# A change to a kernel

A Trainium2 kernel in raw Bass. Each change is traced through the code before it is run; then its result is given, and at the end why.

## The inputs

From the reference program:

~~~python
D_MODEL = 1024
BATCH = 1
SEQ = 512
DEPTH = 1
D_MIX = D_MODEL
D_LRU = D_MIX // 2
LRU_BLOCKS = 8
LRU_BLOCK = D_LRU // LRU_BLOCKS
CONV_WIDTH = 4
LRU_C = 8.0
N_HEADS = 8
N_KV_HEADS = 2
GQA_GROUP = N_HEADS // N_KV_HEADS
HEAD_DIM = (D_MIX - D_LRU) // N_HEADS
D_ATTN = N_HEADS * HEAD_DIM
WINDOW = 128
BLOCK_Q = 128
D_FF = 2816
RMS_EPS = 1e-6
D_IN = 2 * D_LRU + (N_HEADS + 2 * N_KV_HEADS) * HEAD_DIM
MASK_VALUE = -1e30
DEPTH_2 = 2
GRID_W = 64
CTX_LEN = 256
N_MIXERS = 4
D_FF_2 = -(-8 * D_MODEL // (3 * 256)) * 256
DEEPNORM_ALPHA = (2 * DEPTH_2) ** 0.25
DEEPNORM_BETA = (8 * DEPTH_2) ** -0.25
LN_EPS = 1e-5
ROPE_BASE = 10000.0
CHUNK = 64
NEG_INF = -1e30
RET_HEADS = 4
RET_DK = D_MODEL // RET_HEADS
RET_DV = 2 * RET_DK
NA_HEADS = 16
NA_DH = D_MODEL // NA_HEADS
NA_WIN_ROWS = 8
NA_WIN_COLS = 16
NA_QBLOCK_W = 16
NA_BAND_W = NA_QBLOCK_W + NA_WIN_COLS
MLA_HEADS = 16
MLA_NOPE = 64
MLA_ROPE = 32
MLA_V = 64
MLA_Q_LORA = 512
MLA_KV_LORA = 256
MLA_QBLOCK = 128
def setup_inputs(seed=0):
    out = dict(first_inputs(seed))
    for name, value in second_inputs(seed + 1).items():
        if name != "x":
            out[name + "_2"] = value
    return out
def setup_inputs(seed=0):
    import zlib
    import numpy as np
    out = dict(_drawn_inputs(seed))
    spreads = {}
    factors = {'b_rg': 23.322,
     'b_ig': 8.0,
     'ffn2_post_g': 3.373,
     'ada_b_2': 5.858,
     'ln_g_2': 2.856,
     'ln_b_2': 2.764,
     'na_rpb_2': 64.0}
    for name, (base, spread) in spreads.items():
        noise = np.random.default_rng([zlib.crc32(name.encode()), seed]).standard_normal(out[name].shape)
        drawn = base * np.exp(spread * noise) if base else spread * noise
        out[name] = __import__('jax').numpy.asarray(drawn.astype(out[name].dtype))
    for name, factor in factors.items():
        out[name] = (out[name] * factor).astype(out[name].dtype)
    return out
~~~

## The kernel

This version passes the check below. Parts that the changes do not touch are left out, as marked.

~~~python
import itertools
import math
import numpy as np
from collections import deque
from contextlib import ExitStack
import concourse.bass as bass
from concourse import mybir
ALU = mybir.AluOpType
ACT = mybir.ActivationFunctionType
F32 = mybir.dt.float32
F32R = mybir.dt.float32r
P = 128
# ... lines 13 to 15 left out
DC = D // P
FC = 2816 // P
SLOT = 1024
NR = 3
NH = 4
PARTS1 = (6, 8, 8)
PARTS2 = (3, 3, 4, 4, 4, 4)
# ... lines 23 to 27 left out
SEG2 = ((0, 512), (512, 256))
SUB1 = ((0, 256), (256, 256))
SUB2 = ((512, 256), (0, 256), (256, 256))
SUB3 = ((0, 256), (256, 256), (512, 256))
ACC = 12560
LAST_SQ = 6656
GATE = 4608
COND, ADA_OUT = 6656, 8704
# ... lines 36 to 42 stand in the diff
    ("hid", 3072), ("hid", 3456), ("hid", 7168), ("hid", 7552)] + [("m", 6656 + 384 * i) for i in (19, 20, 5, 6, 15, 16, 17, 18, 7, 8, 9, 10)]
PARAMS = [
    ("ffn1_pre_g", 8), ("ffn1_post_g", 8), ("mix_pre_g", 8), ("conv_w", 16), ("conv_b", 4),
    ("b_rg", 4), ("b_ig", 4), ("lam", 4), ("g_mix", 8), ("mix_post_g", 8),
# ... lines 47 to 57 left out
NTT, NVV, NSA, NBM, NZERO, NMSK, NSM = 4096, 5120, 9728, 10752, 12288, 13696, 14900
# ... lines 59 to 90 left out
        for it, piece in self.order:
# ... lines 92 to 95 left out
    def wait_ge(self, name, key):
        if not self.board.real:
            return
        s = self.board[name]
        v = s.when[key]
        if self.passed.get(name, 0) < v:
            self.passed[name] = v
            self.engine.wait_ge(s.sem, v)
def insort(some, x):
    lo, hi = 0, len(some)
    while lo < hi:
# ... lines 107 to 109 left out
        else:
            hi = mid
# ... lines 112 to 123 left out
        self.then, self.due, self.at, self.done = [], LATE, 0.0, False
# ... lines 125 to 133 left out
class Plan(dict):
# ... lines 135 to 141 left out
    def wait_ge(self, name, key):
        own = self.made.get((name, key))
        self.waits.append(own if own and own.engine == self.engine else (name, key))
    def play(self, part, items):
        for it in items:
# ... lines 147 to 184 left out
        it, piece = self.here
# ... lines 186 to 192 left out
        it = op.item
# ... lines 194 to 198 left out
    def arrange(self):
        every = [op for some in self.ops.values() for op in some]
        blocks, families = [], {}
        for some in self.ops.values():
            before = {}
            for op in some:
                last = blocks[-1] if blocks else None
# ... lines 206 to 225 left out
        after = {id(a): b for some in self.ops.values() for a, b in zip(some, some[1:])}
# ... lines 227 to 253 left out
        return op.done or op in block or op.engine not in (block[0].engine, "tensor", "sync") and all(self.coming(x, block) for x in op.takes_of)
# ... lines 255 to 258 left out
    def run(self, families):
        heads = {engine: [] for engine in self.ops}
        doing, order = {engine: [] for engine in self.ops}, {engine: [] for engine in self.ops}
        free, table, landed = dict.fromkeys(self.ops, 0.0), None, 0.0
# ... lines 263 to 313 left out
def schedule(known=()):
    items, weights = [], []
    owner, turn, chains = {}, {}, {}
    slots, ra, gate_slot = {}, {"a": 0, "b": 0}, {}
    lows, adds = [], []
    ready_x, acc_read = {}, {}
    where, low, closing, closed, spare = {}, {}, set(), {}, []
    state = {"coming": 0, "pair": None, "hid_free": [], "misc_free": [], "h_free": [], "acc_free": [], "held": None, "begin": True}
    bank6 = (0, 1, 2, 3, 4, 5)
    def put(kind, **kw):
        items.append(Work(kind=kind, id=len(items), **kw))
        return items[-1]
    def bank(some=bank6):
# ... lines 327 to 329 left out
    def seat(b, signal, key):
        before = owner.get(b, [])
        owner[b] = [(signal, key)]
        return before
# ... lines 334 to 341 left out
    def free(keys, *events):
        for k in keys:
            slots[k] = list(events)
    def step(s):
        wait = next(chains[s][1], None)
        if wait is None:
# ... lines 348 to 364 left out
    def pair(src1, src2):
        pid = len(weights)
        weights.extend(((pid, (src1, src2)), q) for q in QUADS)
# ... lines 368 to 393 left out
    def assign_half(slot, after):
        j = take_coming()
        where[j] = slot
        (pid, srcs), q = known[j]
        low[j] = "lo_dve"
        if q == "A11":
            for which in range(2):
# ... lines 401 to 410 stand in the diff
        if chains or state["begin"] or state["held"] is not None:
            low[j] = "lo_dve"
        else:
            turn["low"] = turn.get("low", 0) + 1
            low[j] = ("lo_dve", "lo_pool")[turn["low"] % 2]
        put("prep", j=j, slot=slot, after=after, lo=low[j], q="")
        lows.append(j)
        split(0 if state["held"] is None else 1)
# ... lines 419 to 430 left out
        slot = where[j]
# ... lines 432 to 435 left out
        elif slot in closing:
# ... lines 437 to 442 left out
    def columns(specs, segs, batch=1, banks=None, between=None):
        last = None
        for i in range(0, len(specs), batch):
            some = specs[i:i + batch]
            held = [block(sp[0], sp[1]) for sp in some]
            for si, (t0, n) in enumerate(segs):
                for (_, _, nk, src, outs), j in zip(some, held):
                    for base, emptier, post in outs:
                        force_tokens(t0, n)
                        ready(j)
                        b = bank(banks) if banks else bank()
                        g = put("mm", w=j, slot=where[j], lo=low[j], base=base, nk=nk, src=src, t0=t0, n=n, bank=b, po=0,
                                before=seat(b, emptier, len(items)))
                        last = ("ps", g.id)
                        tick(nk * (n + 32) / 800)
                        post(g)
                    if si == len(segs) - 1:
                        over(j, *last)
            if between:
                for _ in some:
                    between()
        return last
# ... lines 465 to 482 left out
    def by_steps(specs, segs, banks=(), seats=None):
# ... lines 484 to 519 left out
    def rows(*a, **kw):
        for _ in rows_by_group(*a, **kw):
            pass
    def rows_by_group(srcs, ver, after, key, dest, order=(4, 5, 0, 1, 2, 3), pairs=False, banks=(), early=0, low_dest=None):
        held = [block(s, (SLOT,)) for s in srcs]
        banks, late = list(banks), []
        size = 2 if pairs else 1
        for i in range(0, 6, size):
# ... lines 528 to 532 left out
            last = i + size == 6
# ... lines 534 to 545 left out
            for g in late:
                put("rows_split" if low_dest else "rows_copy", g=g.id, bank=g.bank, after=after, key=(key, g.tt), dst=dest(g.tt),
                    low=low_dest and low_dest(g.tt))
            late = []
            if not (early and i + 1 == early):
                yield
    def sum_add(inst, s, c, tile, ready, square, after=(), late=False):
        it = dict(inst=inst, s=s, c=c, tile=tile, ready=ready, square=square, after=list(after), off=0, keys=[])
# ... lines 554 to 577 left out
    def root(inst, s, eps, b, before):
# ... lines 579 to 582 left out
        off, after, keys = tmp("b", 256)
# ... lines 584 to 629 left out
        before = seat(b, "ln_t", (inst, 7, s))
# ... lines 631 to 638 left out
        before = []
# ... lines 640 to 675 left out
    def ffn(f, gu, dn, parts, segs, subs, ends, ver, down, scaled, between=None, first=6, whole=1, steps=together, begun=None, per=48, ahead=None, halves=None):
        pitch = 512 if len(segs) == 1 else 768
        c0 = 0
        over_hid = state["hid_free"]
        gates = {i: state["misc_free"] for i in range(4)}
        places = sum(2 * size - (first + 4 if pi == 0 else 4) for pi, size in enumerate(parts)) + DC * (len(parts) - 1)
        done = itertools.count()
        def spread():
# ... lines 684 to 686 left out
        for pi, size in enumerate(parts):
            def gate_post(k, pi=pi):
                def post(g):
# ... lines 690 to 694 left out
                    put("gate", f=f, key=(f, pi, k, g.t0), g=g.id, bank=g.bank, po=g.po, t0=g.t0, n=g.n, slot=i % 4,
                        after=gates[i % 4], scaled=bool(scaled))
                    gates[i % 4] = [("drain_dve", ("up", f, pi, k, g.t0))]
                    gate_slot[f, pi, k, g.t0] = i % 4
                return post
            def up_post(k, pi=pi, over_hid=over_hid):
                def post(g):
                    off, after, keys = tmp("b", g.n)
                    put("up", f=f, key=(f, pi, k, g.t0), g=g.id, bank=g.bank, po=g.po, t0=g.t0, n=g.n, k=k, pitch=pitch,
                        slot=gate_slot[f, pi, k, g.t0], off=off, after=after, over=over_hid, scaled=bool(scaled),
                        turned=f == "f3" and pi == len(parts) - 1 and g.n == 512,
                        los=[(f, pi, k, s) for s in range(g.t0 // 256, (g.t0 + g.n) // 256)])
                    put("up_lo", f=f, t0=g.t0, n=g.n, k=k, pitch=pitch, off=off,
                        los=[(f, pi, k, s) for s in range(g.t0 // 256, (g.t0 + g.n) // 256)])
                    free(keys, ("hid_lo", (f, pi, k, g.t0 // 256)))
                return post
            specs = []
            for k in range(size):
                specs.append(((gu, c0 + k), (SLOT,), DC, ("h", ver), [(0, "drain_dve" if scaled else "drain_act", gate_post(k))]))
                specs.append(((gu, FC + c0 + k), (SLOT,), DC, ("h", ver), [(0, "drain_dve", up_post(k))]))
            if pi == 0:
                steps(specs[:first], subs)
                specs = specs[first:]
                if begun:
                    begun()
                if halves:
                    token_sums(f, ver, halves, over_hid + gates[0] + closed[9] + closed[10])
            if halves and specs:
                last_h = seven_products(f, ver, gu, [(pi, k, c0 + k) for k in range(size - len(specs) // 2, size)], halves, gates, over_hid, pitch,
                                        pi == len(parts) - 1)
            elif specs:
                columns(specs[:-4], segs, between=spread)
                last_h = columns(specs[-4:], segs)
            post = lambda j, pi=pi: lambda g: down(pi)[1](pi, j, g)
            if pi == len(parts) - 1 and size < 8:
                specs = [((dn, (j, j + 1), c0, size), (2, size * P), size, ("hid", f, pi, pitch),
                          [(0, down(pi)[0], post(j)), (size * P, down(pi)[0], post(j + 1))]) for j in range(0, DC, 2)]
            else:
                specs = [((dn, j, c0, size), (size * P,), size, ("hid", f, pi, pitch), [(0, down(pi)[0], post(j))]) for j in range(DC)]
            if pi == len(parts) - 1:
                if halves:
                    back_to_slots(halves)
                    state["acc_free"] = [last_h]
                    state["misc_free"] = state["misc_free"] + [last_h]
                if ahead:
                    ahead()
                state["h_free"] = [last_h]
                if whole:
                    columns(specs[:whole], segs)
                last = columns(specs[whole:], ends, batch=len(specs) - whole if whole else 4)
            else:
                last = columns(specs, segs, between=spread)
            over_hid = [last]
            c0 += size
        state["hid_free"] = over_hid
        state["misc_free"] = state["misc_free"] + [e for i in range(4) for e in gates[i]]
    def token_sums(f, ver, n, after):
        for t0 in (512, 0, 256):
            force_tokens(t0, 256)
        after = after + [("ps", ("root", "l00v", s)) for s in range(3)]
        for c in range(DC // 2):
            put("t_full", f=f, ver=ver, c=c, n=n, after=after)
            put("t_add", f=f, c=c, n=n)
            put("t_hi", f=f, c=c, n=n, after=after)
            put("t_lo", f=f, c=c, n=n)
        read = [("ps", max(it.id for it in items if it.kind == "group"))]
        for c in range(DC // 2):
            put("t4_full", f=f, ver=ver, c=c, n=n)
            put("t4_hi", f=f, c=c, n=n, after=read)
            put("t4_lo", f=f, c=c, n=n, after=read)
        for i in range(6):
            slots["w", i] = [e for ab, o in (("a", 0), ("b", 1024)) for k in range(4) if o + k * 256 < i * n + n and o + k * 256 + 256 > i * n
                             for e in slots.get((ab, k), [])]
# ... lines 768 to 774 left out
    def seven_products(f, ver, gu, blocks, n, gates, over_hid, pitch, turned):
        for pi, k, c in blocks:
            key = (f, pi, k)
            ops = pair((gu, c), (gu, FC + c))
            banks = {"P1": bank(), "P2": bank(), "P5": bank()}
            banks.update(P6=banks["P1"], P7=banks["P1"], P4=banks["P1"], P3=banks["P5"])
            ids = {}
            def product(name, q, x, before):
                j = ops[q]
                ready(j)
                g = put("seven", w=j, slot=where[j], lo=low[j], name=name, f=f, ver=ver, x=x, n=n, bank=banks[name],
                        first=name in ("P1", "P2", "P5"), before=before)
                ids[name] = g.id
                tick(4 * (n + 32) / 800)
                over(j, "ps", g.id)
            def snap(name):
                off, after, keys = wide()
                put("snap", key=(*key, name), g=ids[name], bank=banks[name], n=n, off=off, after=after)
                return off, keys
            def gate_slot():
                i = turn.get("gate", 0)
                turn["gate"] = i + 1
                return i % 4
            def add(name, copied, off, g, out, after=()):
                put("seven_add", key=(*key, name), off=off, g=ids[g], bank=banks[g], n=n, out=out, after=list(after), snap=(*key, copied))
            def up(half, gate, source):
                off, after, keys = wide()
                los = [(f, pi, k, s) for s in ((0,), (1, 2))[half]]
# ... lines 803 to 836 stand in the diff
            def post_(pi, j, g):
                put("down_f", f=f, pi=pi, j=j, g=g.id, bank=g.bank, po=g.po, t0=g.t0, n=g.n, after=state["misc_free"],
                    f_before=[(f, pi - 1, j, s) for s in range(g.t0 // 256, (g.t0 + g.n) // 256)],
                    fs=[(f, pi, j, s) for s in range(g.t0 // 256, (g.t0 + g.n) // 256)])
# ... lines 841 to 845 left out
        ffn(f, gu, dn, PARTS1, SEG1, SUB1, SUB1, ver, down, True, between, **kw)
    def gated(inst, layer, g, last, chain, x_first):
# ... lines 848 to 858 left out
    def first_mixer():
        pro, over_hid = state["misc_free"], state["hid_free"]
# ... lines 861 to 872 left out
        def whole(spec, b=7):
            state["h_free"] = [columns([spec], SEG1, banks=(b,))]
        def v_turn(h, b):
            put("v_turn", h=h, bank=b, before=seat(b, "drain_act", ("v_turn", h)))
        w_free = {0: pro, 1: pro, 2: pro, 3: over_hid, 4: [("att_ps", ("turn", 1, 0))], 5: over_hid, 7: [("att_ps", ("turn", 2, 1))]}
        def scores(n):
            before = [seat(2 * kv, "drain_dve", ("att", 2 * n + kv)) + seat(2 * kv + 1, "drain_dve", ("att", 2 * n + kv)) for kv in range(2)]
# ... lines 880 to 885 left out
        def turn_weights(i, banks=(4, 5)):
            KT = 1 if i < 2 else 2
            put("att_turn", i=i, KT=KT, banks=banks, before=[seat(banks[kt], "drain_act", ("att", i, kt)) for kt in range(KT)],
                after=pro if i < 2 else [("att_ps", ("out", i - 2))])
        def attend(n):
            before = seat(6, "drain_dve", ("att_o", n, 1))
            for kv in range(2):
                put("att_out", i=2 * n + kv, n=n, kv=kv, KT=1 if n == 0 else 2, before=before if kv == 0 else [], after=pro)
        def gates(c):
            for gi in range(2):
                b = bank((0, 1, 2, 3))
                put("lru_gate", c=c, gi=gi, bank=b, before=seat(b, "drain_act", ("lru_gate", c, gi)))
# ... lines 898 to 902 left out
        def root_sums(inst, s, b, ks, root=True):
# ... lines 904 to 922 left out
        between = {1: lambda: v_turn(0, 6), 4: lambda: scores(0), 7: lambda: scores(1), 9: lambda: probs(0)}
# ... lines 924 to 1066 left out
    def retention():
# ... lines 1068 to 1100 left out
        def attend(h):
            lows = []
            for what, t0, i in order:
                n, at, kt, last = (512, 256)[t0 == 512], place[t0, i], keys[t0][i], i == len(keys[t0]) - 1
                if what == "s":
                    b = score_bank[t0, i]
                    if at[1] == 0:
                        taken = ov["p"][at[0]]
# ... lines 1109 to 1128 left out
        def finish(h, t0, n):
# ... lines 1130 to 1133 left out
            put("ret_finish", h=h, t0=t0, n=n, bank=b, before=seat(b, "drain_act", ("ret_rs", h, t0)), offs=[v[0] for v in t[t0]], after=rs_after)
            put("ret_recip", h=h, t0=t0, n=n)
        def gates(h):
# ... lines 1137 to 1154 left out
            return columns([(("ret_g", h * 4 + c), (SLOT,), DC, ("h", 4), [(0, "drain_act", lambda g, c=c: post(g, c))]) for c in range(4)],
                           SEG2[::-1] if h == n_head - 1 else SEG2)
        v_rows(0)
        pro = state["misc_free"]
        put("ret_setup", after=pro)
        ov.update(oc=pro, p=[pro, pro, pro], st=pro, sg={0: pro, 512: pro})
# ... lines 1161 to 1184 left out
    def neighbourhood():
        pro = state["misc_free"]
        ov = {"v": pro}
        vslot = lambda tt: tt if tt < 4 else tt + 3
# ... lines 1189 to 1196 left out
        o_specs = [(("na_o", j), (SLOT,), DC, ("yn",), [(0, "drain_dve", o_post(j))]) for j in range(DC)]
        o_steps = by_steps(o_specs[:4], SUB1, (6, 7))
        def closing():
            state["acc_free"] = [("drain_dve", ("na_s", 1, 15, hd)) for hd in range(2)] + [("bm", (1, 3, 2, 1)), ("d_misc", "mask2")]
        for half in range(2):
            if half == 0:
                rows([("na_v", 0, blk) for blk in range(4)], 6, pro, ("na_v", 0), lambda tt: NVV + vslot(tt) * 512, (0, 1, 2, 3, 4, 5), True)
            else:
                for _ in v_rows:
                    pass
            if half == 0:
                late = pro + [("ps", ("root", "l01v", 2))]
                put("na_setup", after=late)
                for k in range(6):
                    weights_free[k] = pro if k < 2 else [e for ab in "ab" for i in range(4) for e in slots.get((ab, i), [])]
                for k in range(4):
                    turned_free[k] = [("h_hi", (6, 7, 2))] if k < 2 else pro
                    strip_free[k] = late
                for k in range(6):
                    bias_free[k] = late
            def taken(pair):
                return [("na_ps", ("s", (pair - 2) // 4, (pair - 2) % 4 * 4 + 3, 1))] if pair > 1 else pro + closed[7] + closed[8]
            def queries(pair):
                half, c = divmod(pair, 4)
                post = lambda g: put("na_q", half=half, c=c, g=g.id, bank=g.bank, after=taken(pair))
                columns([(("na_qk", pair), (SLOT,), DC, ("h", 6), [(0, "drain_dve", post)])], SEG1, banks=(6, 7))
            def keys(pair):
                half, c = divmod(pair, 4)
                post = lambda g: put("na_k", half=half, c=c, g=g.id, bank=g.bank, t0=g.t0, n=g.n, after=taken(pair))
                state["h_free"] = [columns([(("na_qk", 8 + pair), (SLOT,), DC, ("h", 6), [(0, "drain_dve", post)])], SEG2, banks=(6, 7))]
# ... lines 1227 to 1233 left out
            def scores(p, half=half):
                c, b = divmod(p, 4)
                at = [p % 3 * 2 + hd for hd in range(2)]
                put("na_scores", half=half, p=p, c=c, b=b, at=at, after=[weights_free[k] for k in at],
                    before=[seat(hd, "drain_dve", ("na_s", half, p, hd)) for hd in range(2)])
# ... lines 1239 to 1242 left out
            def turn_weights(p, half=half):
                at, to = [p % 3 * 2 + hd for hd in range(2)], [p % 2 * 2 + hd for hd in range(2)]
                put("na_turn", half=half, p=p, at=at, to=to, after=[turned_free[k] for k in to],
                    before=[seat(2 + hd, "drain_act", ("na_t", half, p, hd)) for hd in range(2)])
                for hd in range(2):
                    weights_free[at[hd]] = [("na_ps", ("t", half, p, hd))]
            def attend(p, half=half):
                c, b = divmod(p, 4)
                to = [p % 2 * 2 + hd for hd in range(2)]
                before = [seat(4 + hd, "drain_dve", ("na_yh", half, c, hd)) if b == 0 else [] for hd in range(2)]
# ... lines 1253 to 1310 left out
        free([(ab, i) for ab in "ab" for i in range(4)], ("na_ps", ("t", 1, 15, 1)))
# ... lines 1312 to 1314 left out
        last = columns(o_specs[4:], SUB1, batch=4)
# ... lines 1316 to 1329 left out
        for slot in (4, 5, 6):
# ... lines 1331 to 1337 left out
    def ada_or_context(due):
        only_ada(due)
        c = next(context, None) if ada["n"] >= 48 and all(s in closed for s in (4, 5, 6)) else None
        if c is not None:
            put("ctx_load", c=c, after=closed[6])
            mod_send(c, 2, [(f"d_xc{c}", 0)], closed[4] + closed[5])
    first_ffn("f2", 3, "gu2", "dn2", "ffn2_post_g",
              lambda j, s: ("x_sum", ("nm", j, s)),
              lambda c, s: mod_send(c, s, [("x_sum", ("nf2", c, s))], state["h_free"]), ada_or_context,
              whole=0, begun=lambda: closing.update((4, 5, 6)))
    retention()
    chain3 = lambda s: layer_norm_chain(s, "l01", 1, lambda c, s: [("drain_dve", ("l01", 5, c, s))], after_ln("l01", 6, 1, 1, 0), s < 2)
    g3 = gated("l01", 0, 5, 5, chain3, lambda j, s: [("x_out", ("l00", j, s))])
    def values_ahead():
        for slot in (7, 8):
            give(slot, [("drain_dve", ("l01", 0, 7, s)) for s in range(2)])
    ffn("f3", "gu3", "dn3", PARTS2, SEG2, SUB2, SUB3, 5, lambda pi: ("drain_dve", g3), None, whole=0, ahead=values_ahead, halves=384)
    neighbourhood()
    def store(c, s):
        put("store", c=c, s=s)
    chain4 = lambda s: layer_norm_chain(s, "l11", 3, lambda c, s: [("drain_dve", ("l11", 2, c, s))], store, False)
    g4 = gated("l11", 1, 5, 2, chain4, lambda j, s: [("x_out", ("l10", j, s))])
    ffn("f4", "gu4", "dn4", PARTS1, SEG1, SUB1, SUB1, 7, lambda pi: ("drain_dve", g4), None)
    force_tokens(0, 512)
# ... lines 1362 to 1364 left out
    loads, preps, raws = [], {}, {}
    for it in items:
        if it.kind in ("ada", "load") or it.kind == "prep" and not it.q:
            it["raw"] = len(loads)
# ... lines 1369 to 1378 stand in the diff
            else:
                it["src"], it["shape"] = weights[it.j]
            preps[it.j] = it
        if it.kind == "prep_lo":
            it.update(preps[it.j], kind="prep_lo")
    return items, loads
class Tiles:
# ... lines 1386 to 1420 left out
    def block(self, part, slot, n):
# ... lines 1422 to 1424 left out
            return self.weight(part, slot, 0, n)
        if slot > 6:
            c0 = (slot - 7) * 4 + part * 2
            return self.XW[:, :].rearrange("p (c t) -> p c t", t=768)[:, c0:c0 + n // 512, 0:512]
# ... lines 1429 to 1436 stand in the diff
        if name == "T4":
            return self.h(part, c, n, n)
        where, o = PIECES[c * 6 + SUMS.index(name) * 2 + part]
        return (self.MW if where == "m" else self.HID)[:, o:o + n]
    def full(self, name, c, n):
        where, o = PIECES[24 + c % 2 if name == "T4" else c * 6 + SUMS.index(name) * 2 + 1]
        return (self.M if where == "m" else self.LRU)[:, o:o + n]
    def token_parts(self, it, part, t):
        if not it.turned:
# ... lines 1446 to 1551 left out
def halves(t0, n):
# ... lines 1553 to 1559 left out
def sync_program(e, w, S, m, dram, items, loads):
# ... lines 1561 to 1564 left out
    def ring(upto):
        while loaded[0] < min(upto, len(loads)):
            r = loaded[0]
            loaded[0] += 1
            if r >= NR:
                old = loads[r - NR]
# ... lines 1571 to 1607 left out
        elif it.kind in ("prep", "ada", "load"):
# ... lines 1609 to 1655 left out
def tensor_program(e, w, S, m, items):
    def products(out, whi, wlo, xhi, xlo, first, last, shared=False):
# ... lines 1658 to 1728 left out
    def rows(it):
        k, j = it.k, it.w
        w.wait_ge(it.lo, j)
        o = k % 2 * 512
        for g in it.groups:
            wait_h(it.ver, k, g.tt * P, P)
            if k == 0:
                wait_all(g.before)
            done = products(m.PS[:, g.bank, :], m.h(0, k, g.tt * P, P), m.h(1, k, g.tt * P, P),
                            m.weight(0, it.slot, o, 512), m.weight(1, it.slot, o, 512), k == 0, k == 7)
            if k == 7:
                done.then_inc(*S["ps"].of(g.id))
        if it.last and k % 2 == 1 and k < 7:
            done.then_inc(*S["used"].of(j))
# ... lines 1743 to 1758 left out
        e.matmul(out, m.one1024, m.acc(it.s, 7), start=True, stop=True).then_inc(*S["ps"].of(("mean", it.inst, it.s)))
# ... lines 1760 to 1820 left out
    def att_out(it):
# ... lines 1822 to 1824 left out
        for kt in range(it.KT):
            tt = it.n - (it.KT - 1) + kt
# ... lines 1827 to 1912 left out
def scalar_program(e, w, S, m, items):
# ... lines 1914 to 1938 left out
    def snap(it):
        w.wait_ge("ps", it.g)
        wait_all(it.after)
        e.copy(m.tmp(it.off, it.n), m.PS[:, it.bank, 0:it.n]).then_inc(*S["snap"].of(it.key))
    def seven_silu(it):
# ... lines 1944 to 1947 left out
        key, t = it.key[:3], m.tmp(it.off, it.n)
# ... lines 1949 to 1966 left out
        key = (it.inst, it.s, it.c)
# ... lines 1968 to 1991 left out
        e.activation(m.tmp(it.off, 256), x, ACT.Identity, scale=scale, bias=bias).then_inc(*S["h_full"].of((4, it.c, it.s)))
# ... lines 1993 to 2005 left out
        e.activation(m.tmp(it.uoff, 256), t, ACT.Identity, scale=scale, bias=bias).then_inc(*S["h_full"].of((it.ver, it.c, it.s)))
# ... lines 2007 to 2027 left out
    def up(it):
        w.wait_ge("drain_dve", it.g)
        wait_all(it.over)
        e.copy(m.hid(0, it.k, it.pitch, it.t0, it.n), m.tmp(it.off, it.n)).then_inc(*S["hid_hi"].of(it.los[0]))
# ... lines 2032 to 2212 left out
def vector_program(e, w, S, m, items):
# ... lines 2214 to 2220 left out
    def prep_lo(it):
        j = it.j
        if j in HALVED:
            for half in range(2):
# ... lines 2225 to 2227 left out
                w.wait_ge("hi", (j, half))
                e.tensor_tensor(m.WLO[:, it.slot, some], m.RAW[:, j, some], m.WHI[:, it.slot, some], ALU.subtract).then_inc(
                    *S["lo_dve"].of((j, half), j))
        elif it.lo == "lo_dve":
            n = 512 if it.q else math.prod(it.shape)
            if it.q[:1] == "S":
                w.wait_ge("wadd", (it.pid, it.q))
            else:
                w.wait_ge(f"d_ring{it.raw % NR}", it.raw)
            w.wait_ge("hi", j)
            e.tensor_tensor(m.block(1, it.slot, n), m.raw(it), m.block(0, it.slot, n), ALU.subtract).then_inc(*S["lo_dve"].of(j))
    def wadd(it):
        r1, r2 = it.raws
        q11, q12, q21, q22, s2 = m.quad(r1, "A11"), m.quad(r1, "A12"), m.quad(r2, "A21"), m.quad(r2, "A22"), m.quad(r1, "S2")
        if it.q == "S3":
            w.wait_ge(f"d_ring{r2 % NR}", r2)
            w.wait_ge("hi", it.pid)
            w.wait_ge("lo_dve", it.pid)
            done = e.tensor_tensor(q11, q11, q21, ALU.subtract)
        elif it.q == "S1":
            w.wait_ge("wadd", (it.pid, "S3"))
            done = e.tensor_tensor(q21, q21, q22, ALU.add)
        elif it.q == "S2":
            w.wait_ge("wadd", (it.pid, "S3"))
            wait_all(it.taken)
# ... lines 2253 to 2261 stand in the diff
        out = m.at(GATE + it.out * 512, it.n) if it.out is not None else t
        w.wait_ge("ps", it.g)
        w.wait_ge("snap", it.snap)
        wait_all(it.after)
        e.tensor_tensor(out, t, m.PS[:, it.bank, 0:it.n], ALU.add).then_inc(*S["drain_dve"].of(it.key))
    def seven_up(it):
        s, t = m.at(GATE + it.slot * 512, it.n), m.tmp(it.off, it.n)
        if it.source is None:
# ... lines 2270 to 2273 left out
        else:
            w.wait_ge("drain_dve", (*it.key[:3], "C22"))
            w.wait_ge("silu", (*it.key[:3], "C12"))
            wait_all(it.after)
            done = e.tensor_tensor(t, s, m.tmp(it.source, it.n), ALU.mult)
        done.then_inc(*S["drain_dve"].of((*it.key[:3], "up", it.key[3])))
    def seven_lo(it):
        key, t = it.key[:3], m.tmp(it.off, it.n)
        w.wait_ge("hid_hi", (*key, "half", it.key[3]))
        for (out, src), (hi, _) in zip(m.token_parts(it, 1, t), m.token_parts(it, 0, t)):
            done = e.tensor_tensor(out, src, hi, ALU.subtract)
        done.then_inc(*S["hid_lo"].of((*key, "half", it.key[3]), *it.los))
    def t_full(it):
        n = it.n
        wait_all(it.after)
        for t, c, t0 in (("T1", it.c, 0), ("T3", it.c, n), ("T2", it.c + 4, n)):
            for s in halves(t0, n):
                w.wait_ge("h_lo", (it.ver, c, s))
            e.tensor_tensor(m.full(t, it.c, n), m.h(0, c, t0, n), m.h(1, c, t0, n), ALU.add).then_inc(*S["t_sum"].of((it.f, t, it.c)))
    def t4_full(it):
# ... lines 2294 to 2296 left out
        for s in halves(0, n):
            w.wait_ge("h_lo", (it.ver, it.c + 4, s))
        e.tensor_tensor(full, m.h(0, it.c + 4, 0, n), m.h(1, it.c + 4, 0, n), ALU.add).then_inc(*S["t_sum"].of((it.f, "T4", it.c)))
        for part in range(2):
            w.wait_ge("t_lo", (it.f, "T2", it.c))
            w.wait_ge("t_sum", (it.f, "T4", it.c) if part == 0 else (it.f, "T4 hi", it.c))
            done = e.tensor_tensor(full, full, m.turned("T2", part, it.c, n), ALU.subtract)
            done.then_inc(*(S["t_full"].of((it.f, "T4", it.c)) if part else S["t_sum"].of((it.f, "T4 hi", it.c))))
    def t4_lo(it):
        w.wait_ge("t_hi", (it.f, "T4", it.c))
        wait_all(it.after)
        e.tensor_tensor(m.turned("T4", 1, it.c, it.n), m.full("T4", it.c, it.n), m.turned("T4", 0, it.c, it.n), ALU.subtract).then_inc(
            *S["t_lo"].of((it.f, "T4", it.c)))
    def t_add(it):
        f11, f12, f22 = (m.full(t, it.c, it.n) for t in SUMS)
        w.wait_ge("t_sum", (it.f, "T2", it.c))
        e.tensor_tensor(f11, f12, f11, ALU.subtract).then_inc(*S["t_full"].of((it.f, "T1", it.c)))
        w.wait_ge("t_full", (it.f, "T1", it.c))
        e.tensor_tensor(f12, f22, f12, ALU.subtract).then_inc(*S["t_full"].of((it.f, "T3", it.c)))
        w.wait_ge("t_full", (it.f, "T3", it.c))
        e.tensor_tensor(f22, f22, f11, ALU.subtract).then_inc(*S["t_full"].of((it.f, "T2", it.c)))
    def t_lo(it):
        for i, t in enumerate(SUMS):
# ... lines 2320 to 2322 left out
            if t == "T1":
                w.wait_ge("t_full", (it.f, "T2", it.c))
            e.tensor_tensor(m.turned(t, 1, it.c, it.n), m.full(t, it.c, it.n), m.turned(t, 0, it.c, it.n), ALU.subtract).then_inc(
                *S["t_lo"].of((it.f, t, it.c)))
    def sums(it):
        if it.c < 2:
            return
        acc, key = m.acc(it.s, it.c), (it.inst, it.s, it.c)
        old = acc
# ... lines 2332 to 2335 left out
        else:
            old = m.x(it.c - 2, it.s * 256, 256, it.inst)
# ... lines 2338 to 2372 left out
    def rms_send(it):
        hi, lo = m.h(0, it.c, it.s * 256, 256), m.h(1, it.c, it.s * 256, 256)
# ... lines 2375 to 2414 left out
    def ada_add(it):
        layer = it.layer
        w.wait_ge("ada", (layer, 47, 1))
        for who in range(2):
# ... lines 2419 to 2421 left out
            for g in (1, 4):
                v = m.mod(layer, who, g, 0, 8)
                e.tensor_scalar(v, v, 1.0, None, ALU.add).then_inc(*S["mod"].of((layer, "one", who), (layer, "last")))
            w.wait_ge("mod", (layer, "one", who))
            for idx, (lay, wh, ln, g) in enumerate(BEHIND):
                if (lay, wh) == (layer, who):
# ... lines 2428 to 2431 left out
                    e.tensor_tensor(v, v, m.mod(layer, who, g, 0, 8), ALU.add).then_inc(*S["mod"].of((layer, "last")))
# ... lines 2433 to 2439 left out
            e.tensor_tensor(s, m.ps(it), m.rs(it.t0, it.n), ALU.mult).then_inc(*S["drain_dve"].of(it.g))
    def up(it):
        s, t = m.at(GATE + it.slot * 512, it.n), m.tmp(it.off, it.n)
        w.wait_ge("ps", it.g)
        if it.scaled:
            w.wait_ge("gate_pool", (it.f, *it.los[0][1:3], it.t0))
        else:
            w.wait_ge("drain_act", ("gate", it.f, *it.los[0][1:3], it.t0))
        wait_all(it.after)
        out, ps = t, m.ps(it)
        if it.turned:
            out, s, ps = t.rearrange("p (c r) -> p c r", r=8), s.rearrange("p (r c) -> p c r", c=64), ps.rearrange("p (r c) -> p c r", c=64)
        e.tensor_tensor(out, s, ps, ALU.mult).then_inc(
            *S["drain_dve"].of(it.g, ("up", it.f, *it.los[0][1:3], it.t0)))
    def up_lo(it):
        t = m.tmp(it.off, it.n)
        w.wait_ge("hid_hi", it.los[0])
        e.tensor_tensor(m.hid(1, it.k, it.pitch, it.t0, it.n), t, m.hid(0, it.k, it.pitch, it.t0, it.n), ALU.subtract).then_inc(
            *S["hid_lo"].of(*it.los))
    def down_f(it):
# ... lines 2460 to 2463 left out
        for key in it.f_before:
            w.wait_ge("drain_act" if it.pi == 1 else "drain_dve", key)
        e.tensor_tensor(f, f, m.ps(it), ALU.add).then_inc(*S["drain_dve"].of(it.g, *it.fs))
    def gated(it):
# ... lines 2468 to 2471 left out
        out, ps, old = x, m.ps(it), x
        if it.turned:
            out, ps = x.rearrange("p (c r) -> p c r", r=8), ps.rearrange("p (r c) -> p c r", c=64)
            old = m.x(it.j, 0, 512).rearrange("p (r c) -> p c r", c=64) if it.first else out
        e.scalar_tensor_tensor(out=out, in0=ps, scalar=m.mod(it.layer, it.who, it.gm, it.j), in1=old,
                               op0=ALU.mult, op1=ALU.add).then_inc(*S["drain_dve"].of(it.g, *it.xs))
    def mix_lambda(it):
# ... lines 2479 to 2485 left out
        e.tensor_tensor(en, mn, lam, ALU.min).then_inc(*then("en"))
        yield
        w.wait_ge("lru_act", "en")
        e.tensor_scalar(den, en, 2.0, None, ALU.add).then_inc(*then("den"))
        w.wait_ge("lru_dve", "den")
        e.reciprocal(sp, den).then_inc(*then("sp"))
        w.wait_ge("lru_dve", "sp")
        e.tensor_tensor(ratio, en, sp, ALU.mult).then_inc(*then("ratio"))
        w.wait_ge("lru_dve", "ratio")
        e.tensor_tensor(z, ratio, ratio, ALU.mult).then_inc(*then("z"))
        w.wait_ge("lru_dve", "z")
        e.tensor_scalar(pl, z, 1.0 / 15, 1.0 / 13, ALU.mult, ALU.add).then_inc(*then("pl"))
        w.wait_ge("lru_dve", "pl")
        for k in (11, 9, 7, 5, 3, 1):
            e.tensor_tensor(pl, pl, z, ALU.mult).then_inc(*then(("m", k)))
            w.wait_ge("lru_dve", ("m", k))
            e.tensor_scalar(pl, pl, 1.0 / k, None, ALU.add).then_inc(*then(("a", k)))
            w.wait_ge("lru_dve", ("a", k))
        e.tensor_tensor(pl, pl, ratio, ALU.mult).then_inc(*then("pr"))
        w.wait_ge("lru_dve", "pr")
        e.tensor_scalar(mn, lam, 0.0, None, ALU.min).then_inc(*then("min"))
        w.wait_ge("lru_dve", "min")
        e.scalar_tensor_tensor(out=cls, in0=pl, scalar=-2.0, in1=mn, op0=ALU.mult, op1=ALU.add).then_inc(*then("c1"))
        w.wait_ge("lru_dve", "c1")
# ... lines 2510 to 2514 left out
    def scaled(it):
        dst, src, rs = m.at(it.dst, it.n), m.ps(it), m.rs(it.t0, it.n)
        w.wait_ge("ps", it.g)
        for s in halves(it.t0, it.n):
            w.wait_ge("rs", ("mixp", s))
        wait_all(it.after)
        if it.by is None:
# ... lines 2522 to 2525 left out
    def conv(it):
# ... lines 2527 to 2530 left out
        e.tensor_scalar(y, m.xl(c, 0, 512), m.par("conv_w", c), m.par("conv_b", c), ALU.mult, ALU.add).then_inc(*S["lru_dve"].of(("cv", c, 0)))
        for j in range(1, 4):
            yield
            w.wait_ge("lru_dve", ("cv", c, j - 1))
            e.scalar_tensor_tensor(out=y, in0=m.xl(c, j, 512), scalar=m.par("conv_w", j * 4 + c), in1=y, op0=ALU.mult, op1=ALU.add).then_inc(
# ... lines 2536 to 2545 left out
    def rec_c(it):
        th = m.lru("th", it.c)
        w.wait_ge("lru_act", ("sq", it.c))
        e.scalar_tensor_tensor(out=th, in0=m.xl(it.c, 0, L), scalar=1.0, in1=th, op0=ALU.add, op1=ALU.mult).then_inc(*S["lru_dve"].of(("t1", it.c)))
# ... lines 2550 to 2552 left out
    def rec_e(it):
        u = m.lru("u", it.c)
        w.wait_ge("lru_act", ("root", it.c))
# ... lines 2556 to 2559 left out
        e.tensor_tensor_scan(m.xl(it.c, 0, 512), m.lru("a", it.c), u, 0.0, ALU.mult, ALU.add).then_inc(*S["lru_h"].of(it.c))
# ... lines 2561 to 2634 left out
    def qk_rope(it):
# ... lines 2636 to 2638 left out
        for half in range(2):
            u, v = m.tmp(it.offs[half * 2], 512), m.tmp(it.offs[half * 2 + 1], 512)
            s1, s2 = (cos, sin) if half == 0 else (sin, cos)
# ... lines 2642 to 2645 left out
            e.tensor_tensor(u, m.PS[:, it.b0, :], s1, ALU.mult).then_inc(*S["drain_dve"].of(it.g0))
# ... lines 2647 to 2649 left out
            e.tensor_tensor(v, m.PS[:, it.bank, :], s2, ALU.mult).then_inc(*S["drain_dve"].of(it.g))
            w.wait_ge("drain_dve", it.g)
            e.tensor_tensor(u, u, v, ALU.subtract if half == 0 else ALU.add).then_inc(*S["qk"].of((h, wq, half)))
    def qk_lo(it):
        h, wq = it.h, it.w
        wait_all(it.after)
        for half in range(2):
# ... lines 2657 to 2659 left out
            hi = m.ret_qk(0, wq, half, 0, 512)
            e.tensor_tensor(m.ret_qk(1, wq, half, 0, 512), m.tmp(it.offs[half * 2], 512), hi, ALU.subtract).then_inc(*S["qk_lo"].of((h, wq, half)))
    def qk_ctx(it):
        w.wait_ge("qk_hi", (it.h, it.w, it.k, "ctx"))
        wait_all(it.after)
        hi = m.ret_qk(0, it.w, it.k, 512, 256)
# ... lines 2666 to 2824 left out
        S = Board(lambda name: ctx.enter_context(nc.semaphore(name)))
# ... lines 2826 to 2864 left out
def lay_out(i):
# ... lines 2866 to 2892 left out
    gates = np.zeros((P, 2, 4, P), np.float32)
# ... lines 2894 to 2936 left out
~~~

## The check

Each version is built for the chip and then run in the instruction-level simulator with its race detector on. The run must end, and the outputs must be finite and agree with the reference within bounds. A version can fail by a data race, a semaphore race, a deadlock, NaN or inf, wrong values, a read of memory that it has not written, or a refusal by the build. The simulator fills memory that was never written with NaN and refuses most reads of bytes that still belong to an earlier tile. The race detector takes semaphore waits and drains, with what follows from them, as order. Queue order serves between TensorE's matmuls and transposes, except in the row-tile case below; on another engine it does not order a compute instruction's write after an earlier compute instruction's read, whatever the distance. It also counts as data races, when nothing orders them, two engines on one PSUM bank and 32-partition quadrant, reads included; two matmuls from different row tiles of one tiling mode into one bank and quadrant; and two Pool instructions in which different Q7 cores both read or both write the same 16 partitions, the cores being counted from each operand's start partition. A wait on an engine's compute instruction covers its earlier compute instructions. Most reads of SBUF or PSUM bytes last written under another tensor's name are refused, padding included.

## Change 1, to the kernel above

~~~diff
--- before.py
+++ after.py
@@ -36,7 +36,7 @@
 HALVED = (0, 1)
 HEAD_ORDER = (0, 4, 1, 5, 2, 6, 3, 7)
 BEHIND = [(0, 0, 0, 3), (0, 1, 0, 3), (1, 0, 1, 0), (1, 1, 1, 0), (1, 0, 2, 3)]
-QUADS = ("A11", "A12", "S2", "S1", "S3", "S4", "A22")
+QUADS = ("A11", "S1", "S2", "S4", "S3", "A12", "A22")
 HALF = 20
 SUMS = ("T1", "T3", "T2")
 PIECES = [("m", 4096)] + [("m", 6656 + 384 * i) for i in (0, 1, 2, 3, 4, 11, 12, 13, 14)] + [
@@ -401,10 +401,12 @@
                 put("load", pid=pid, which=which, src=srcs[which])
         put("prep", j=j, slot=slot, after=after, lo=low[j], q=q, pid=pid)
         put("prep_lo", j=j)
-        if q == "A12":
-            for name in ("S3", "S1", "S2", "S4"):
+        if q == "A11":
+            for name in ("S3", "S1", "S2"):
                 put("wadd", pid=pid, q=name, old=state["pair"])
             state["pair"] = pid
+        if q == "S2":
+            put("wadd", pid=pid, q="S4", old=None)
     def assign(slot, after):
         j = take_coming()
         where[j] = slot
@@ -803,34 +805,34 @@
                 if turned:
                     los = los[:0] if half == 0 else [(f, pi, k, s) for s in range(3)]
                 it = dict(f=f, key=(*key, half), k=k, pitch=pitch, t0=half * n, n=n, slot=gate, source=source, off=off, over=over_hid,
-                          bank=banks["P4"], g=ids["P4"], los=los, turned=turned)
+                          bank=banks["P4"], g=ids.get("P4"), los=los, turned=turned)
                 put("seven_up", after=after, **it)
                 put("seven_lo", **it)
                 free(keys, ("hid_lo", (*key, "half", half)))
             product("P1", "A11", "B11", seat(banks["P1"], "drain_dve", (*key, "up", 0)))
             s1, keys1 = snap("P1")
+            product("P5", "S1", "T1", seat(banks["P5"], "drain_dve", (*key, "C12")))
+            s5, keys5 = snap("P5")
+            product("P6", "S2", "T2", [("snap", (*key, "P1"))])
+            s2, keys2 = snap("P6")
+            product("P3", "S4", "B22", [("snap", (*key, "P5"))])
+            gate2 = gate_slot()
+            add("C12", "P6", s2, "P3", gate2, gates[gate2])
+            free(keys2, ("drain_dve", (*key, "C12")))
+            put("seven_silu", key=(*key, "C12"), slot=gate2, n=n)
+            gates[gate2] = [("drain_dve", (*key, "up", 1))]
+            product("P7", "S3", "T3", [("snap", (*key, "P6"))])
+            add("C22", "P5", s5, "P7", None)
             product("P2", "A12", "B21", seat(banks["P2"], "drain_dve", (*key, "C11")))
             gate1 = gate_slot()
             add("C11", "P1", s1, "P2", gate1, gates[gate1])
             free(keys1, ("drain_dve", (*key, "C11")))
             put("seven_silu", key=(*key, "C11"), slot=gate1, n=n)
             gates[gate1] = [("drain_dve", (*key, "up", 0))]
-            product("P6", "S2", "T2", [("snap", (*key, "P1"))])
-            s2, keys2 = snap("P6")
-            product("P5", "S1", "T1", seat(banks["P5"], "drain_dve", (*key, "C12")))
-            s5, keys5 = snap("P5")
-            product("P7", "S3", "T3", [("snap", (*key, "P6"))])
-            add("C22", "P5", s5, "P7", None)
-            product("P3", "S4", "B22", [("snap", (*key, "P5"))])
-            gate2 = gate_slot()
-            add("C12", "P6", s2, "P3", gate2, gates[gate2])
-            free(keys2, ("drain_dve", (*key, "C12")))
-            put("seven_silu", key=(*key, "C12"), slot=gate2, n=n)
-            gates[gate2] = [("drain_dve", (*key, "up", 1))]
+            up(1, gate2, s5)
+            free(keys5, ("drain_dve", (*key, "up", 1)))
             product("P4", "A22", "T4", [("drain_dve", (*key, "C22"))])
             up(0, gate1, None)
-            up(1, gate2, s5)
-            free(keys5, ("drain_dve", (*key, "up", 1)))
         return "ps", ids["P4"]
     def first_ffn(f, ver, gu, dn, post, x_ready, send, between, **kw):
         def down(pi):
@@ -1369,10 +1371,10 @@
             loads.append(it)
         if it.kind == "load":
             raws[it.pid, it.which] = it.raw
-            it["last"] = [(it.pid + QUADS.index(q), low[it.pid + QUADS.index(q)]) for q in (("S3", "S4"), ("S1", "A22"))[it.which]]
+            it["last"] = [(it.pid + QUADS.index(q), low[it.pid + QUADS.index(q)]) for q in (("S4", "S3", "A12"), ("S1", "S2", "A22"))[it.which]]
         if it.kind == "wadd":
             it["raws"] = raws[it.pid, 0], raws[it.pid, 1]
-            it["taken"] = [("hi", it.old + 2), ("lo_dve", it.old + 2), ("wadd", (it.old, "S4"))] if it.old is not None else []
+            it["taken"] = [(name, it.old + QUADS.index("S4")) for name in ("hi", "lo_dve")] if it.old is not None else []
         if it.kind == "prep":
             if it.q:
                 it["raw"] = raws[it.pid, int(it.q in ("A22", "S1"))]
@@ -1429,8 +1431,8 @@
         some, c0 = (self.H[:, part * 6144:(part + 1) * 6144], (slot - 4) * 4) if slot < 6 else (self.XW[:, :], part * 4)
         return some.rearrange("p (c t) -> p c t", t=768)[:, c0:c0 + n // 256, 512:768]
     def quad(self, raw, q):
-        o = 512 if q in ("A12", "A22", "S4") else 0
-        if q == "S2":
+        o = 512 if q in ("A12", "A22") else 0
+        if q in ("S2", "S4"):
             return self.TMP[:, 2304:2816]
         return self.RAW[:, raw % NR, o:o + 512]
     def turned(self, name, part, c, n):
@@ -2253,9 +2255,9 @@
             done = e.tensor_tensor(s2, q22, q11, ALU.subtract)
         else:
             w.wait_ge("wadd", (it.pid, "S2"))
-            w.wait_ge("hi", it.pid + 1)
-            w.wait_ge("lo_dve", it.pid + 1)
-            done = e.tensor_tensor(q12, q12, s2, ALU.subtract)
+            w.wait_ge("hi", it.pid + QUADS.index("S2"))
+            w.wait_ge("lo_dve", it.pid + QUADS.index("S2"))
+            done = e.tensor_tensor(s2, q12, s2, ALU.subtract)
         done.then_inc(*S["wadd"].of((it.pid, it.q)))
     def seven_add(it):
         t = m.tmp(it.off, it.n)
~~~

### Trace

1. The hunks in order.
 - `QUADS`: new order A11, S1, S2, S4, S3, A12, A22, which sets the offsets from `pid`.
 - `assign_half`: wadds S3, S1, S2 are put at A11, and S4 at S2 with `old=None`.
 - `seven_products`: `g=ids.get("P4")`; products run P1, P5, P6, P3, P7, P2, P4; `up(1, ...)` precedes `up(0, ...)`. Touched are three PSUM banks, the wide TMP slots, the gate slots, and the `ps`, `snap`, `drain_dve`, `silu`, `hid_hi`, `hid_lo` semaphores.
 - load `last` lists: the waits that release a RAW slot. `taken`: the wait before TMP 2304:2816 is rewritten.
 - `quad`: S4 moves from RAW into TMP 2304:2816, beside S2.
 - `wadd` S4: waits on S2's `hi` and `lo_dve`, and writes `s2`.

2. Is each product paired with the right weight? `ops[q]` is indexed by name. The PE order A11, S1, S2, S4, S3, A12, A22 equals the new `QUADS`, so weights are taken in the order in which they are split. This closes.

3. Weight sums, for a pair with pid p. S3 = A11 - A21 goes into q11 after `hi` and `lo_dve` of p. S1 goes into q21 after wadd S3, which has read A21. S2 = q22 - q11 goes into TMP after wadd S3. S4 = q12 - s2 goes into TMP after `hi` and `lo_dve` of p+2, the readers of S2. q12 keeps A12, so the later A12 prep at p+5 still finds it. Is q12 loaded by then? It is in r1, the same load as A11, whose `hi` S3 waited for. Writing s2 in place with the same pattern as input and output raises no shift of addresses. All operands are SBUF on VectorE, which is legal.

4. Reuse of TMP by the next pair. Its wadd S2 runs `wait_all(it.taken)`, now `hi` and `lo_dve` at `old + 3`, S4's two readers. S4 came after S2's readers, so all four reads are covered. Its own S4 has `old=None`, hence an empty `taken`, and it waits on its own S2. Closed.

5. RAW release. Load 0 is read by A11, S3, A12 splits and by wadds S3, S2, S4. The list is S4, S3, A12: `lo_dve` of S4 follows wadd S4, which follows S2. Load 1 is read by the A22 and S1 splits and wadds S3, S1, S2; its list S1, S2, A22 covers them. With NR = 3 the second load of the next pair waits on A12 at offset 5, which that pair does not depend on later loads for. No cycle shows in the printed lines.

6. PSUM sums. P1's bank holds P1, then P1+P6, then +P7, then +P4. P5's bank holds P5, then P5+P3. P6 waits `snap` P1, P3 waits `snap` P5, P7 waits `snap` P6, P4 waits `drain_dve` C22. C12 = snap(P1+P6) + (P5+P3); C22 = snap(P5) + (P1+P6+P7); C11 = snap(P1) + P2. The `first` flag is still set only for P1, P2, P5, one open group in each bank. The seats hand over on C11, C12 and ("up", 0), the last reader of each bank. Numerically and bank-wise this closes.

7. Temporaries. Per block the wide slots are s1, s5, s2, one for up(1), one for up(0): five claims against six 384-wide slots, with every `free` inside the block. s5 is rewritten in place by C22, since `out` is None, and read by up(1) after `drain_dve` C22. Gate slots: gate2 then gate1, each with its own `gates[...]` list read before it is replaced. Closed.

8. up(1) with `g` None. In VectorE's `seven_up` the branch with a source waits on C22 and silu C12 and reads `m.tmp(it.source)`, not the bank. `seven_lo` does not use `it.g` either. The ScalarE handler is left out in part, so nothing is concluded from it.

9. The swap of the halves and `los`. `los` is `((0,), (1, 2))[half]` and the tokens are 0:384 and 384:768. Key s=1 covers tokens 256:512, thus part of half 0, yet half 1 signals it. Before the change half 0's `seven_lo` came earlier on VectorE. Now half 1 signals s=1 first. Does a plain part suffer? Its down products use `columns(specs, segs, between=spread)` with SEG2: segment (0, 512) needs s=0 and s=1, and s=0 comes from half 0. Segment (512, 256) needs only half 1. So PARTS2 parts 1 to 4 survive on that ground.

10. The last part, pi = 5, size 4, is `turned`. There `los = los[:0] if half == 0 else [(f, pi, k, s) for s in range(3)]`. Half 0 signals no token key, and half 1 signals all three: `done.then_inc(*S["hid_lo"].of((*key, "half", it.key[3]), *it.los))`. This was sound while half 1's subtract came second. With up(1) first, keys (f3, 5, k, 0..2) are reached while half 0 of that k is unwritten.
 - For k = 0, 1, 2: the next block's half 1 comes later on VectorE, so the wait for k+1 would cover them.
 - For k = 3: half 0 is the last one and no token key follows it.

11. Can something else order k = 3, half 0, before the down products? Half 0's up waits for P4, since `source is None` takes the P4 bank; then ScalarE writes the high part, then VectorE writes `token_parts(it, 1, t)`. On the PE the down products follow P4: `columns(specs[whole:], ends, batch=... 4)` with SUB3, first segment (0, 256), nk = 4. Their source is ("hid", f, 5, 768).
 - Bank seats: the three banks after the last block's carry older drains by round robin. Even the P1 bank's owner is ("up", 0), which precedes the high and low writes of hid.
 - `h_free` is P4's own `ps` event, the wrong direction.
 - The tensor-side wait lines for "hid" are left out. The token keys exist in `los` for that wait, and half 0's empty list shows that it is not made on the "half" keys.
 So the first down group's k = 3 matmuls read half 0's hid bytes with only half 1's signal behind them.

12. What is seen? The hid bytes there were written by an earlier part under the same tensor, so the read gives stale finite data rather than NaN. The PE read and the ScalarE/VectorE writes have no semaphore between them. The Trainium skill says the engines are independent and that unsynchronised access to one memory is a hazard, so the detector has a pair to report.

13. Weighing: the weight sums, TMP sharing and PSUM chain hold. The swapped halves break the meaning of `los` in the turned last part of f3, for its last block, on any schedule that keeps the written order. Wrong values would follow from the same place, but the missing order is met first. The forecast is a data race on the hid tensor.

Verdict before the run: it fails with a data race (chance of passing: 9 in 100).

### Result

The version failed with a data race.

~~~text
RaceCondition: Single-core race (core 0)
WRITE(t_hid) without proper synchronization with prior op READ(t_hid) which is PE instruction #11360, but this WRITE is only synchronized with PE instructions through #11336.
Prior Instruction I-14347 :  PE Matmult out=[dt.float32@ps_set+512:[[4096, 128], [1, 256]]] in=[dt.float32r@t_hid_set+2304:[[8192, 128], [1, 256]], dt.float32r@t_whi_set+2944:[[4096, 128], [1, 128]]] start_tensor_calc=False stop_tensor_calc=True tile_size=(128, 128) tile_position=(0, 0)  update:S[ps]++1
Current Instruction I-22063 : ACT TensorCopy wait:S[drain_dve]>=566 out=[dt.float32r@t_hid_set+2304:[[8192, 128], [1, 6], [8, 64]]] in=[dt.float32@t_tmp_set+1536:[[2840, 128], [1, 384]]]  update:S[hid_hi]++1
~~~

## Trying a fix

Steps 10 and 11 found this fault. PE #11360 reads t_hid+2304 (k = 3 at pitch 768), tokens 0:256; ACT I-22063 writes half 0 there, six runs of 64, too late. Half 0 must now signal the turned keys, and plain s = 1, which straddles both halves.

~~~diff
--- before.py
+++ after.py
@@ -802,7 +802,7 @@
             def up(half, gate, source):
                 off, after, keys = wide()
-                los = [(f, pi, k, s) for s in ((0,), (1, 2))[half]]
+                los = [(f, pi, k, s) for s in ((0, 1), (2,))[half]]
                 if turned:
-                    los = los[:0] if half == 0 else [(f, pi, k, s) for s in range(3)]
+                    los = los[:0] if half == 1 else [(f, pi, k, s) for s in range(3)]
                 it = dict(f=f, key=(*key, half), k=k, pitch=pitch, t0=half * n, n=n, slot=gate, source=source, off=off, over=over_hid,
                           bank=banks["P4"], g=ids.get("P4"), los=los, turned=turned)
~~~

Half 0's low write now carries the turned keys. Its wait for P4 puts it after half 1's, so the down products should follow both halves. Plain parts keep s = 2 on half 1, which alone fills tokens 512:768, and each key is still signalled once. No space or bank changes. The risks are a planner that moves half 1's low write behind half 0's, a left-out reader of the keys, and a later fault that the race hid. Chance of passing: 85 in 100.

The patched version passed the check.

The pass confirms that the moved turned keys order the last half 0 before the down products, in the simulator and not on a chip. The patch cures the fault and gives up only an earlier release of s = 2 there. "Its wait for P4 puts it after half 1's" is false: P4 waits for C22, and VectorE queue order does the rest. No run tested the plain s = 1 move alone. The try's "must" is too strong for that key: by step 9 the segment (0, 512) waits for s = 0 on half 0 as well, if the left-out tensor wait takes both keys.

## Why change 1 failed

A read on another engine needs a wait or barrier that covers the producers of all its bytes, so a shared key that only one of them signals belongs, where they are compute instructions of one engine, on the last of them, unless another wait covers the rest. That rule is from the code and the check. Before the change half 1 came last on VectorE, so its signal covered half 0 too. A chip could be harmed, since PE can read stale hid; the Trainium skill's page "Trainium Architecture — The Big Picture" calls such access a real hazard.

The trace in hindsight. The forecast was right, by the right cause. Step 10 decided it, with step 11 following it to k = 3, half 0; both hold for that block. Step 10's ground for k = 0, 1, 2 is not sound as written, since a wait for k + 1 helps only if it comes before k's read. P4 of the last block waits for its C22, which follows their low writes on VectorE if the left-out planner keeps the written order. The weights start at +2944, that is 2 × 1024 + 512 + 384, so the message names the second down group rather than the first, if slots are 1024 wide; both read those bytes.

The result settles step 11's doubt about the left-out tensor wait: nothing else ordered the pair. Step 7's "six 384-wide slots" agrees with `for i in range(6)` in `token_sums` and `halves=384`, though `wide`, which hands them out, is left out; step 8 leaves the ScalarE handler open. The patched version keeps the new product order, weight sums and swapped halves, so its pass supports steps 2 to 7 for the simulator only. It also moves the plain key of step 9, which the failing run had not shown at fault.

To carry over. When a change swaps two producers of which only one signals the shared keys, check that the signalling one still runs last or that the readers wait for the other as well, and which first reads its keys release.
